# A change to a kernel

A Trainium2 kernel in raw Bass. Each change is traced through the code before it is run; then its result is given, and at the end why.

## The inputs

From the reference program:

~~~python
D_MODEL = 1024
BATCH = 1
SEQ = 1024
DEPTH = 1
DEC_BATCH = 8
DEC_SEQ = 4
PAST_LEN = 8192
PAGE_SIZE = 128
D_A = D_MODEL // 2
H_A = 4
DK = D_A // H_A
DV = D_A // H_A
D_B = D_MODEL - D_A
POOL_WINDOWS = (2, 4, 8, 16)
POOL_GROUP = D_B // len(POOL_WINDOWS)
POOL_HIST = max(POOL_WINDOWS) - 1
D_MIX = D_A + D_B
D_IN = 4 * D_A + D_B
CHUNK = 64
N_EXPERTS = 32
TOP_K = 4
D_FF = 1024
SWIGLU_LIMIT = 7.0
SWIGLU_ALPHA = 1.702
EPS = 1e-6
kernel_name = "hymba_hgrn2_pool_moe_adaln_step"
_drawn_inputs = setup_inputs
def setup_inputs(seed: int = 0) -> dict:
    key = jax.random.key(seed)
    ks = jax.random.split(key, 24)
    f32 = jnp.float32
    nrm = lambda k, shp, s: jax.random.normal(k, shp, f32) * s
    return {
        "x_prompt": nrm(ks[0], (BATCH, SEQ, D_MODEL), 1.0),
        "x_sample": nrm(ks[1], (DEC_BATCH, DEC_SEQ, D_MODEL), 1.0),
        "state_hgrn": nrm(ks[2], (DEPTH, DEC_BATCH, H_A, DK, DV), 0.5),
        "state_pool": nrm(ks[3], (DEPTH, DEC_BATCH, POOL_HIST, D_B), 1.0),
        "c_prompt": nrm(ks[4], (BATCH, D_MODEL), 1.0),
        "c_sample": nrm(ks[5], (DEC_BATCH, D_MODEL), 1.0),
        "w_ada": nrm(ks[6], (DEPTH, D_MODEL, 6 * D_MODEL), 0.5 * D_MODEL ** -0.5),
        "b_ada": nrm(ks[7], (DEPTH, 6 * D_MODEL), 0.02),
        "norm1": 1.0 + nrm(ks[8], (DEPTH, D_MODEL), 0.02),
        "norm2": 1.0 + nrm(ks[9], (DEPTH, D_MODEL), 0.02),
        "w_in": nrm(ks[10], (DEPTH, D_MODEL, D_IN), D_MODEL ** -0.5),
        "lower_bounds": nrm(ks[11], (DEPTH + 1, D_A), 0.5),
        "hgrn_norm": 1.0 + nrm(ks[12], (DEPTH, H_A, DV), 0.02),
        "w_pool": nrm(ks[13], (DEPTH, len(POOL_WINDOWS), POOL_GROUP, POOL_GROUP), POOL_GROUP ** -0.5),
        "pool_scale": 1.0 + nrm(ks[14], (DEPTH, D_B), 0.1),
        "w_out": nrm(ks[15], (DEPTH, D_MIX, D_MODEL), D_MIX ** -0.5),
        "w_router": nrm(ks[16], (DEPTH, D_MODEL, N_EXPERTS), D_MODEL ** -0.5),
        "b_router": nrm(ks[17], (DEPTH, N_EXPERTS), 0.01),
        "w_gu": nrm(ks[18], (DEPTH, N_EXPERTS, D_MODEL, 2 * D_FF), D_MODEL ** -0.5),
        "b_gu": nrm(ks[19], (DEPTH, N_EXPERTS, 2 * D_FF), 0.02),
        "w_down": nrm(ks[20], (DEPTH, N_EXPERTS, D_FF, D_MODEL), D_FF ** -0.5),
        "b_down": nrm(ks[21], (DEPTH, N_EXPERTS, D_MODEL), 0.02),
        "final_norm": 1.0 + nrm(ks[22], (D_MODEL,), 0.02),
    }
def setup_inputs(seed=0):
    import zlib
    import numpy as np
    out = dict(_drawn_inputs(seed))
    spreads = {}
    factors = {'norm1': 3.156,
     'norm2': 3.0,
     'hgrn_norm': 5.531,
     'b_router': 20.056,
     'b_gu': 8.0,
     'b_down': 42.403,
     'final_norm': 7.897}
    for name, (base, spread) in spreads.items():
        noise = np.random.default_rng([zlib.crc32(name.encode()), seed]).standard_normal(out[name].shape)
        drawn = base * np.exp(spread * noise) if base else spread * noise
        out[name] = __import__('jax').numpy.asarray(drawn.astype(out[name].dtype))
    for name, factor in factors.items():
        out[name] = (out[name] * factor).astype(out[name].dtype)
    return out
~~~

## The kernel

This version passes the check below. Parts that the changes do not touch are left out, as marked.

~~~python
from contextlib import ExitStack
import concourse.bass as bass
from concourse import mybir
F32 = mybir.dt.float32
F32R = mybir.dt.float32r
I32 = mybir.dt.int32
U32 = mybir.dt.uint32
ALU = mybir.AluOpType
ACT = mybir.ActivationFunctionType
AX = mybir.AxisListType.X
P = 128
D = 1024
KT = D // P
# ... lines 14 to 18 left out
NTOK = 1024
NB, TS = 8, 4
NS = NB * TS
TILES = NTOK // P
NT = NTOK + NS
NC = 1 + NB
MODS = 6
SH1, SC1, G1, SH2, SC2, G2 = range(MODS)
E = 32
TOPK = 4
FF = 1024
FT = FF // P
# ... lines 31 to 42 stand in the diff
    def __init__(self, nc, phase):
        super().__init__()
        self.nc, self.phase = nc, phase
    def __missing__(self, name):
        self[name] = self.nc.alloc_semaphore(f"{self.phase}_{name}")
        return self[name]
    def clear(self):
        self.nc.clear_and_free_semaphores(list(self.values()))
        self.nc.all_engine_barrier()
def first_tile(t):
    return isinstance(t, int) and t == 0
def modulation(nc, a, scratch):
    NP = MODS * D // 512
    BUF = 3
    s = Signals(nc, "ada")
    with ExitStack() as ctx:
        def sb(name, shape, dt=F32):
            return ctx.enter_context(nc.sbuf_tensor(name, shape, dt))
        wada = [sb(f"wada{j}", [P, KT, 512]) for j in range(BUF)]
# ... lines 62 to 64 left out
        sig = sb("sig", [NC, D])
        ident = sb("identa", [P, P])
        cT = sb("cT", [P, KT * NC])
        blank = sb("blank", [P, SLOTS // P, 2], I32)
        pt = ctx.enter_context(nc.psum_tensor("pt", [P, 512], F32))
# ... lines 70 to 73 left out
        def _(sp):
            sp.dma_start(c9[0:1, :], a["c_prompt"]).then_inc(s["c_in"], 16)
            sp.dma_start(c9[1:NC, :], a["c_sample"]).then_inc(s["c_in"], 16)
            with sp.Fori(0, NP // BUF) as i:
                for j in range(BUF):
# ... lines 79 to 82 left out
                    sp.dma_start(bada[j][:, :], a["b_ada"][0:1, cols].broadcast_to([NC, 512])).then_inc(s[f"b_in{j}"], 16)
        @block.gpsimd
        def _(pool):
            pool.memset(ident[:, :], 0.0).then_inc(s["ident0"], 1)
            pool.wait_ge(s["ident0"], 1)
            pool.affine_select(out=ident[:, :], in_=ident[:, :], compare_op=ALU.not_equal, fill=1.0,
                               base=0, pattern=[[-1, P]], channel_multiplier=1).then_inc(s["ident"], 1)
            pool.memset(blank[:, :, 0], 0)
            pool.iota(blank[:, :, 1], [[1, SLOTS // P]], base=NT * TOPK, channel_multiplier=SLOTS // P).then_inc(s["blank"], 1)
            pool.wait_ge(s["blank"], 1)
            pool.dma_start(scratch["slots"].rearrange("(p n) c -> p n c", p=P), blank[:, :, :]).then_inc(s["list_out"], 16)
# ... lines 94 to 139 left out
def mixing(nc, a, scratch, out, keep):
    s = Signals(nc, "mix")
    with ExitStack() as ctx:
        def sb(name, shape, dt=F32):
            return ctx.enter_context(nc.sbuf_tensor(name, shape, dt))
        probs, pdense = keep["probs"], keep["pdense"]
        ident = keep["ident"]
# ... lines 147 to 200 left out
        im = {n: sb("im_" + n, [P, E]) for n in ("m", "t", "cum", "le", "lem", "hot")}
        ic = sb("ic", [P, 16])
        tab_f = sb("tab_f", [ITEMS + 1, 3], I32)
# ... lines 204 to 208 left out
        pA, pB, pQ, pF, pV, pI, pG, pW = (ctx.enter_context(nc.psum_tensor(n, [P, 512], F32))
# ... lines 210 to 249 left out
                sp.sem_inc(s["met"], 1)
# ... lines 251 to 286 left out
        def pe_tile(pe, t, T, G, blocks, sample):
# ... lines 288 to 294 left out
            for half, bank in enumerate((pA, pB)):
                pe.wait_ge(s["h1"], 2 * t + half + 1)
                for c in range(4):
                    kt = half * 4 + c
# ... lines 299 to 366 left out
            else:
# ... lines 368 to 378 left out
                for j in range(NB):
                    bank = (pG, pF)[j % 2]
# ... lines 381 to 401 left out
            for half, bank in enumerate((pA, pB)):
                pe.wait_ge(s["h2"], 2 * t + half + 1)
                for c in range(4):
                    kt = half * 4 + c
# ... lines 406 to 531 left out
            dve.sem_inc(s["met"], 1)
# ... lines 533 to 570 left out
        def dve_tile(dve, t, T, G, blocks, sample):
# ... lines 572 to 608 left out
                dve.sem_inc(s["met"], 1)
# ... lines 610 to 644 left out
            if sample:
                for j in range(NB):
                    dve.wait_ge(s["S_s_mm"], j + 1)
                    bank = (pG, pF)[j % 2]
                    for m in range(H):
                        c = m * NS + j * TS + TS - 1
                        dve.scalar_tensor_tensor(out=S0[:, j, m, :], in0=S0[:, j, m, :], scalar=eb[:, c:c + 1],
                                                 in1=bank[:, m * P:(m + 1) * P], op0=ALU.mult, op1=ALU.add).then_inc(s["S_s"], 1)
            for j, bank in enumerate((pW, pQ)):
                dve.wait_ge(s["out_mm"], 2 * t + j + 1)
                cut = slice(j * 512, (j + 1) * 512)
                dve.tensor_tensor(h[0:T, cut], bank[0:T, :], gate1[0:T, cut], ALU.mult).then_inc(s["gated"], 1)
# ... lines 657 to 661 left out
            for half in range(2):
                cut = slice(half * 512, (half + 1) * 512)
                dve.scalar_tensor_tensor(out=h[0:T, cut], in0=x[0:T, cut], scalar=rs[0:T, 1:2], in1=mul2[0:T, cut], op0=ALU.mult, op1=ALU.mult).then_inc(s["h20"], 1)
                dve.wait_ge(s["h20"], 2 * t + half + 1)
                dve.tensor_tensor(h[0:T, cut], h[0:T, cut], add2[0:T, cut], ALU.add).then_inc(s["h2"], 1)
# ... lines 667 to 669 left out
        def _(dve):
            dve.sem_inc(s["h2_out"], 16)
            dve.sem_inc(s["slotc_free"], 1)
            dve.wait_ge(s["cnt"], 1)
# ... lines 674 to 680 left out
            dve.tensor_tensor(lbd[:, :], cols[:, 0:H], cols[:, H:2 * H], ALU.subtract).then_inc(s["lbd"], 1)
            dve.wait_ge(s["lb"], 1)
            dve.tensor_scalar(oml[:, :], lb[:, :], -1.0, 1.0, ALU.mult, ALU.add)
            dve.wait_ge(s["rows_in"], 16 * 9)
            dve.scalar_tensor_tensor(out=mul1[:, :], in0=mul1[:, :], scalar=1.0, in1=x[:, :], op0=ALU.add, op1=ALU.mult)
            dve.scalar_tensor_tensor(out=mul2[:, :], in0=mul2[:, :], scalar=1.0, in1=h[:, :], op0=ALU.add, op1=ALU.mult).then_inc(s["x_free"], 1)
# ... lines 687 to 689 left out
            with dve.Fori(1, TILES) as t:
                dve_tile(dve, t, P, P, BLOCKS, False)
            dve.wait_ge(s["rows_s"], 16 * (2 + 5 * NB))
            dve.scalar_tensor_tensor(out=mul1[0:NS, :], in0=mul1[0:NS, :], scalar=1.0, in1=x[0:NS, :], op0=ALU.add, op1=ALU.mult)
            dve.scalar_tensor_tensor(out=mul2[0:NS, :], in0=mul2[0:NS, :], scalar=1.0, in1=h[0:NS, :], op0=ALU.add, op1=ALU.mult).then_inc(s["rows_s_set"], 1)
            dve.wait_ge(s["rows_s_set"], 1)
            dve.memset(A[0:NS, 0:H * NS], 0.0)
            dve_tile(dve, TILES, NS, TS, BLOCKS_S, True)
            dve_route(dve, TILES, NS)
            M = ITEMS + 1
            dve.wait_ge(s["rank_used"], TILES + 1)
            cnt = pos
            dve.wait_ge(s["slotc"], TILES + 1)
            dve.tensor_tensor(cnt[:, :], slot0[:, :], region0[:, :], ALU.subtract).then_inc(s["im0"], 1)
# ... lines 704 to 711 stand in the diff
                step += 1
                dve.wait_ge(s["im0"], step)
            dve.tensor_tensor_scan(im["cum"][:, :], ones[:, 0:E], im["m"][:, :], 0.0, ALU.mult, ALU.add).then_inc(s["im1"], 1)
            dve.wait_ge(s["im1"], 1)
            dve.tensor_scalar(im["le"][0:M, :], im["cum"][0:M, :], iota_p[0:M, 0:1], None, ALU.is_le).then_inc(s["im1"], 1)
            dve.wait_ge(s["im1"], 2)
            dve.tensor_reduce(ic[0:M, 0:1], im["le"][0:M, :], AX, ALU.add)
            dve.tensor_tensor(im["lem"][0:M, :], im["le"][0:M, :], im["m"][0:M, :], ALU.mult).then_inc(s["im1"], 1)
            dve.wait_ge(s["im1"], 3)
            dve.tensor_reduce(ic[0:M, 1:2], im["lem"][0:M, :], AX, ALU.add)
            dve.tensor_scalar(im["hot"][0:M, :], iota_e[0:M, :], ic[0:M, 0:1], None, ALU.is_equal).then_inc(s["im1"], 1)
            dve.wait_ge(s["im1"], 4)
            dve.tensor_tensor(ic[0:M, 2:3], iota_p[0:M, 0:1], ic[0:M, 1:2], ALU.subtract)
            dve.tensor_tensor(im["hot"][0:M, :], im["hot"][0:M, :], cnt[0:M, :], ALU.mult).then_inc(s["im1"], 1)
            dve.wait_ge(s["im1"], 5)
            dve.tensor_reduce(ic[0:M, 3:4], im["hot"][0:M, :], AX, ALU.add)
            dve.tensor_scalar(ic[0:M, 4:5], ic[0:M, 2:3], float(ITEM), None, ALU.mult).then_inc(s["im1"], 1)
            dve.wait_ge(s["im1"], 6)
# ... lines 730 to 750 stand in the diff
            pool.sem_inc(s["met"], 1)
            for c in range(TOPK):
                pool.indirect_dma_start(scratch["slots"][:, :], bass.IndirectOffsetOnAxis(ap=slotc[0:T, c:c + 1], axis=0),
                                        entry[0:T, c, :], None).then_inc(s["listed"], 16)
        def pool_listed(pool, t):
            pool.wait_ge(s["listed"], 64 * t + 64)
            pool.sem_inc(s["slotc_free"], 1)
        def pool_tile(pool, t, T, G, blocks, sample):
            done = t + 1
            n = H * T
            if not first_tile(t):
                pool_route(pool, t - 1, P)
            pool.wait_ge(s["f"], done)
            pool.sem_inc(s["met"], 1)
            pool.tensor_scalar(k[:, 0:n], f[:, 0:n], -1.0, 1.0, ALU.mult, ALU.add).then_inc(s["k"], 1)
# ... lines 766 to 781 left out
            src = vxs if sample else vx[:, :, :].unsqueeze(2)
# ... lines 783 to 786 left out
            for g, w in enumerate(WINDOWS):
                sh = w // 2
                nw = width - sh
                dst = bufs[g % 2][:, 0:(H - g) * nb * nw].rearrange("p (h b t) -> p h b t", b=nb, t=nw)
# ... lines 791 to 793 left out
                pool.tensor_tensor(dst, c[:, :, :, sh:width], c[:, :, :, 0:nw], ALU.add).then_inc(s["win"], 1)
# ... lines 795 to 797 left out
                pool.tensor_tensor(d_out, dst[:, 0, :, nw - tt:nw], ic_v, ALU.mult).then_inc(s["mean"], 1)
                cur, width = dst, nw
            pool.wait_ge(s["mean"], 4 * t + 4)
            pool.tensor_tensor(pw1[:, 0:n].rearrange("p (h b t) -> p h b t", h=H, b=nb), wd[:, 0:n].rearrange("p (h b t) -> p h b t", h=H, b=nb),
                               src[:, :, :, HIST:HIST + tt], ALU.subtract).then_inc(s["pool_d"], 1)
            if not sample:
                pool.wait_ge(s["pool_d"], done)
                pool.sem_inc(s["met"], 1)
# ... lines 806 to 827 left out
        def _(pool):
# ... lines 829 to 873 left out
            pool.tensor_scalar(slot0[:, :], iota_e[:, :], float(REGION), 0.0, ALU.mult, ALU.add)
            pool.tensor_scalar(region0[:, :], iota_e[:, :], float(REGION), 0.0, ALU.mult, ALU.add)
            for g, w in enumerate(WINDOWS):
                last = pool.tensor_scalar(icnt[:, g, :], wd[:, 0:P], float(w), 1.0, ALU.min, ALU.mult)
            last.then_inc(s["cnt"], 1)
            pool.wait_ge(s["icnt_r"], 1)
            pool.engine_nop().then_inc(s["consts"], 1)
            pool.sem_inc(s["carried"], 1)
            def prompt_tile(t):
                pool_tile(pool, t, P, P, BLOCKS, False)
                pool.tensor_copy(vx[:, :, 0:HIST], vx[:, :, P:P + HIST]).then_inc(s["carried"], 1)
            prompt_tile(0)
            with pool.Fori(1, TILES) as t:
                prompt_tile(t)
            pool_tile(pool, TILES, NS, TS, BLOCKS_S, True)
            pool_route(pool, TILES, NS)
            pool.wait_ge(s["listed"], 64 * (TILES + 1))
# ... lines 891 to 1234 stand in the diff
        def sb(name, shape, dt=F32):
            return ctx.enter_context(nc.sbuf_tensor(name, shape, dt))
        def two(name, shape, dt=F32):
            return [sb(f"{name}{j}", shape, dt) for j in range(2)]
        s = Signals(nc, "cmb")
        probs, pdense, ident = keep["probs"], keep["pdense"], keep["ident"]
        gate2, gate2_s, fnorm = sb("gate2", [P, D]), sb("gate2_s", [NS, D]), sb("fnorm", [P, D])
        bdown = sb("bdown", [E, D])
        eps = sb("epsc", [P, 1])
        pr, pd, pT = two("pr", [P, TOPK]), two("pd", [P, E]), two("pT", [E, P])
        yk = two("yk", [P, TOPK, D])
        x1, acc, res, sq = two("x1c", [P, D]), two("acc", [P, D]), two("res", [P, D]), sb("sq", [P, D])
# ... lines 1247 to 1251 left out
        def all_tiles(eng, body, T_last=NS):
            with eng.Fori(0, PAIRS) as i:
                for u in range(2):
                    body(i, u, P, i * 2 + u, False)
# ... lines 1256 to 1273 left out
        def _(sp):
            sp.dma_start(gate2[:, :], scratch["mod"][0:1, G2 * D:].broadcast_to([P, D])).then_inc(s["rows"], 16)
            for j in range(NB):
                sp.dma_start(gate2_s[j * TS:(j + 1) * TS, :], scratch["mod"][1 + j:2 + j, G2 * D:].broadcast_to([TS, D])).then_inc(s["rows"], 16)
            sp.dma_start(fnorm[:, :], a["final_norm"].unsqueeze(0).broadcast_to([P, D])).then_inc(s["rows"], 16)
            sp.dma_start(bdown[:, :], a["b_down"][0]).then_inc(s["rows"], 16)
            def tile(i, u, T, t, sample):
                sp.wait_ge(s[f"sum{u}"], i + 1)
                rows = scratch["y"].rearrange("(t c) d -> t (c d)", c=TOPK)
                sp.dma_start(yk[u][0:T, :, :].rearrange("p c d -> p (c d)"), rows[NTOK:NT, :] if sample else rows[bass.ds(t * P, P), :]).then_inc(s[f"yk{u}"], 16)
                src = scratch["x1"][NTOK:NT, :] if sample else scratch["x1"][bass.ds(t * P, P), :]
                sp.dma_start(x1[u][0:T, :], src).then_inc(s[f"x1{u}"], 16)
# ... lines 1286 to 1311 left out
        def _(act):
# ... lines 1313 to 1317 left out
            def norm(i, u, T, t, sample):
# ... lines 1319 to 1324 left out
                dst = out["y_s"].rearrange("b t d -> (b t) d") if sample else out["y_p"][0, bass.ds(t * P, P), :]
# ... lines 1326 to 1356 left out
def build(nc, a, out):
    def dram(name, shape, dt=F32):
        return nc.dram_tensor(name, shape, dt, kind="Internal").ap()
    scratch = {
# ... lines 1361 to 1367 left out
    with ExitStack() as ctx:
        keep = {
            "probs": ctx.enter_context(nc.sbuf_tensor("probs", [P, TILES + 1, TOPK], F32)),
            "pdense": ctx.enter_context(nc.sbuf_tensor("pdense", [P, TILES + 1, E], F32)),
            "ident": ctx.enter_context(nc.sbuf_tensor("ident", [P, P], F32)),
# ... lines 1373 to 1394 left out
~~~

## The check

Each version is built for the chip and then run in the instruction-level simulator with its race detector on. The run must end, and the outputs must be finite and agree with the reference within bounds. A version can fail by a data race, a semaphore race, a deadlock, NaN or inf, wrong values, a read of memory that it has not written, or a refusal by the build. The simulator fills memory that was never written with NaN and refuses most reads of bytes that still belong to an earlier tile.

## Change 1, to the kernel above

~~~diff
--- before.py
+++ after.py
@@ -31,12 +31,12 @@
 LIMIT = 7.0
 ALPHA = 1.702
 EPS = 1e-6
-ITEM = 256
+ITEM = P
+TAIL = 0
 REGION = -(-NT // ITEM) * ITEM
 SLOTS = E * REGION
 ITEMS = E + NT * TOPK // ITEM
-SIZES = (128, 136, 144, 152, 160, 168, 176, 192, 208, 224, 256)
-IDLE = len(SIZES)
+IDLE = 1
 BLOCKS = (1, 2, 4, 8, 16, 32, 64)
 BLOCKS_S = (1, 2)
 class Signals(dict):
@@ -704,8 +704,8 @@
             dve.wait_ge(s["im0"], 1)
             dve.tensor_scalar(im["m"][:, :], cnt[:, :], 0.0, None, ALU.is_gt).then_inc(s["im0"], 1)
             step = 2
-            for c in range(1, REGION // ITEM):
-                dve.tensor_scalar(im["t"][:, :], cnt[:, :], float(c * ITEM), None, ALU.is_gt).then_inc(s["im0"], 1)
+            for c in range(1, -(-(NT - TAIL) // ITEM)):
+                dve.tensor_scalar(im["t"][:, :], cnt[:, :], float(c * ITEM + TAIL), None, ALU.is_gt).then_inc(s["im0"], 1)
                 step += 1
                 dve.wait_ge(s["im0"], step)
                 dve.tensor_tensor(im["m"][:, :], im["m"][:, :], im["t"][:, :], ALU.add).then_inc(s["im0"], 1)
@@ -730,21 +730,11 @@
             dve.tensor_tensor(ic[0:M, 5:6], ic[0:M, 3:4], ic[0:M, 4:5], ALU.subtract).then_inc(s["im1"], 1)
             dve.wait_ge(s["im1"], 7)
             dve.scalar_tensor_tensor(out=ic[0:M, 6:7], in0=ic[0:M, 0:1], scalar=float(REGION), in1=ic[0:M, 4:5], op0=ALU.mult, op1=ALU.add)
-            dve.tensor_scalar(ic[0:M, 7:8], ic[0:M, 0:1], float(E), float(IDLE), ALU.is_equal, ALU.mult)
-            dve.tensor_scalar(ic[0:M, 8:9], ic[0:M, 5:6], float(SIZES[0]), None, ALU.is_gt).then_inc(s["im1"], 1)
-            step = 8
-            for size in SIZES[1:-1]:
-                dve.wait_ge(s["im1"], step)
-                dve.tensor_tensor(ic[0:M, 7:8], ic[0:M, 7:8], ic[0:M, 8:9], ALU.add).then_inc(s["im1"], 1)
-                dve.wait_ge(s["im1"], step + 1)
-                dve.tensor_scalar(ic[0:M, 8:9], ic[0:M, 5:6], float(size), None, ALU.is_gt).then_inc(s["im1"], 1)
-                step += 2
-            dve.wait_ge(s["im1"], step)
-            dve.tensor_tensor(ic[0:M, 7:8], ic[0:M, 7:8], ic[0:M, 8:9], ALU.add).then_inc(s["im1"], 1)
-            dve.wait_ge(s["im1"], step + 1)
+            dve.tensor_scalar(ic[0:M, 7:8], ic[0:M, 0:1], float(E), float(IDLE), ALU.is_equal, ALU.mult).then_inc(s["im1"], 1)
+            dve.wait_ge(s["im1"], 8)
             dve.tensor_copy(tab_f[:, 0:1], ic[0:M, 7:8])
             dve.tensor_scalar(tab_f[:, 1:2], ic[0:M, 0:1], float(E - 1), None, ALU.min)
-            dve.tensor_scalar(tab_f[:, 2:3], ic[0:M, 6:7], float(SLOTS - ITEM), None, ALU.min).then_inc(s["items"], 1)
+            dve.tensor_scalar(tab_f[:, 2:3], ic[0:M, 6:7], float(SLOTS - ITEM - TAIL), None, ALU.min).then_inc(s["items"], 1)
         def pool_route(pool, t, T):
             done = t + 1
             pool.wait_ge(s["slotc"], done)
@@ -891,344 +881,277 @@
     s.clear()
 def experts(nc, a, scratch):
     s = Signals(nc, "moe")
-    UNITS, GU = FT + 4, FT
-    PIECES, RAW = UNITS // 2, 3
-    SPLIT, AHEAD, BANKS = 4, 3, 3
+    GRAINS, RING = 2 * KT, 8
+    ORDER = [(kt, b) for kt in range(4) for b in range(2)] + [(kt, b) for b in range(2) for kt in range(4, KT)]
+    FREED = [ORDER.index((kt, 1)) + 1 for kt in range(KT)]
+    DN = KT // 2
     with ExitStack() as ctx:
         def sb(name, shape, dt=F32):
             return ctx.enter_context(nc.sbuf_tensor(name, shape, dt))
         def ps(name):
             return ctx.enter_context(nc.psum_tensor(name, [P, 512], F32))
-        raw = [sb(f"raw{j}", [P, 2, KT, 256]) for j in range(RAW)]
-        hi = [sb(f"hi{j}", [P, 2, KT, P], F32R) for j in range(SPLIT)]
-        lo = [sb(f"lo{j}", [P, 2, KT, P], F32R) for j in range(SPLIT)]
+        raw = [sb(f"raw{c}", [P, 2, 1024]) for c in range(KT + DN)]
+        hi = [sb(f"hi{j}", [P, 2, 512], F32R) for j in range(RING)]
+        lo = [sb(f"lo{j}", [P, 2, 512], F32R) for j in range(RING)]
         table = sb("table", [1, (ITEMS + 1) * 3], I32)
         identm = sb("identm", [P, P])
-        idx = sb("idx", [P, 2, 2], I32)
+        bgu = sb("bgu", [2 * E, 2 * FF], F32R)
+        eye = sb("eye", [2 * E, E])
+        sel = sb("sel", [2 * E, P], F32R)
+        idx = sb("idx", [P, 2], I32)
         dest = sb("dest", [P, 2], I32)
-        xg = [sb(f"xg{m}", [P, D]) for m in range(2)]
-        xs = sb("xs", [P, KT, 2, ITEM], F32R)
-        brow = sb("brow", [2 * FT, P])
-        bcol = sb("bcol", [P, 2 * FT])
-        low = [[sb(f"low{j}{u}", [P, ITEM]) for u in range(2)] for j in range(2)]
-        gate, sig, up, glu, act1 = ([sb(f"{n}{j}", [P, ITEM]) for j in range(2)] for n in ("gatem", "sigm", "upm", "glum", "actm"))
-        acts = sb("acts", [P, FT, 2, ITEM], F32R)
-        yT = sb("yT", [P, KT, ITEM])
-        y = [sb(f"y{m}", [P, D]) for m in range(2)]
+        xg = sb("xg", [P, D])
+        xs = sb("xs", [P, KT, 2, P], F32R)
+        gate, sig, up = (sb(n, [P, 512]) for n in ("gatem", "sigm", "upm"))
+        act1 = sb("actm", [P, FF])
+        aT = sb("aT", [P, FT, P])
+        y = sb("y", [P, D])
+        pg = [[ps(f"pg{u}{b}") for b in range(2)] for u in range(2)]
+        py = [ps("py0"), ps("py1")]
         pt = [ps("pt0"), ps("pt1")]
-        pz = [[ps(f"pz{j}{u}").rearrange("p (h n) -> p h n", h=2) for u in range(2)] for j in range(BANKS)]
         block = ctx.enter_context(nc.Block())
-        gu_view = a["w_gu"][0].rearrange("e (k p) (u n) -> e u p k n", p=P, u=2)
-        dn_view = a["w_down"][0].rearrange("e (k p) (q n) -> e q p k n", p=P, n=256)
-        bgu_view = a["b_gu"][0].rearrange("e (j p) -> e j p", p=P)
+        gu_view = a["w_gu"][0].rearrange("e (k p) n -> e k p n", p=P)
+        dn_view = a["w_down"][0].rearrange("e (k p) n -> e p k n", p=P)
         def field(eng, i, c, top):
             return eng.value_load(table[0:1, bass.ds(i * 3 + c, 1)], min_val=0, max_val=top)
-        def per_class(eng, body):
+        def each_item(eng, body):
             with eng.Fori(0, ITEMS) as i:
                 cls = field(eng, i, 0, IDLE)
-                def choose(low, high):
-                    if high - low == 1:
-                        body(i, SIZES[low])
-                        return
-                    mid = (low + high) // 2
-                    with eng.If(cls < mid):
-                        choose(low, mid)
-                    with eng.Else():
-                        choose(mid, high)
                 with eng.If(cls < IDLE):
-                    choose(0, len(SIZES))
-        def raw_unit(k):
-            piece = raw[k // 2 % RAW]
-            if k < GU:
-                return piece[:, :, :, k % 2 * P:(k % 2 + 1) * P]
-            return piece[:, k % 2, :, :].rearrange("p k (u n) -> p u k n", u=2)
+                    body(i)
+        def grain(q):
+            kt, b = ORDER[q % GRAINS]
+            return raw[kt][:, :, b * 512:(b + 1) * 512]
         @block.sync
         def _(sp):
             sp.dma_start(table[:, :], scratch["table"].rearrange("i c -> (i c)").unsqueeze(0)).then_inc(s["table"], 16)
+            for half in range(2):
+                sp.dma_start(raw[KT + DN - 1][half * E:(half + 1) * E, :, :].rearrange("e u n -> e (u n)"), a["b_gu"][0]).then_inc(s["b_in"], 16)
             sp.wait_ge(s["table"], 16)
-            def load(e, q):
-                for u in range(2):
-                    src = (gu_view[bass.ds(e, 1), u, :, :, q * 256:(q + 1) * 256] if q < GU // 2
-                           else dn_view[bass.ds(e, 1), 2 * q - GU + u])
-                    sp.dma_start(raw[q % RAW][:, u, :, :], src.rearrange("o p k n -> (o p) k n")).then_inc(s[f"raw{q % RAW}"], 16)
-            def load_bias(e):
-                sp.dma_start(brow[:, :], bgu_view[bass.ds(e, 1)].rearrange("o j p -> (o j) p")).then_inc(s["brow"], 16)
-            def load_slots(item):
-                first = field(sp, item, 2, SLOTS - ITEM)
-                for m in range(2):
-                    sp.dma_start(idx[:, m, :], scratch["slots"][bass.ds(first + m * P, P), :]).then_inc(s["idx"], 16)
-            load_slots(0)
+            def load(e, c):
+                if c < KT:
+                    dst, src = raw[c][:, :, :].rearrange("p u n -> p (u n)"), gu_view[bass.ds(e, 1), c].rearrange("o p n -> (o p) n")
+                else:
+                    dst, src = raw[c][:, :, :], dn_view[bass.ds(e, 1), :, 2 * (c - KT):2 * (c - KT) + 2, :].rearrange("o p k n -> (o p) k n")
+                sp.dma_start(dst, src).then_inc(s[f"raw{c}"], 16)
             e0 = field(sp, 0, 1, E - 1)
-            load_bias(e0)
-            for q in range(RAW):
-                if q == 1:
-                    sp.wait_ge(s["xg"], 32)
-                load(e0, q)
+            for c in range(KT + DN):
+                if c == KT + DN - 1:
+                    sp.wait_ge(s["bgu"], 1)
+                load(e0, c)
             with sp.Fori(0, ITEMS) as i:
-                cls = field(sp, i, 0, IDLE)
+                cls = field(sp, i + 1, 0, IDLE)
                 with sp.If(cls < IDLE):
-                    e = field(sp, i, 1, E - 1)
                     e_next = field(sp, i + 1, 1, E - 1)
-                    for q in range(RAW, PIECES + RAW):
-                        sp.wait_ge(s["lo"], i * UNITS + 2 * (q - RAW) + 2)
-                        load(e if q < PIECES else e_next, q % PIECES)
-                        if q == RAW + 1:
-                            sp.wait_ge(s["dest"], i + 1)
-                            load_slots(i + 1)
-                        if q == RAW:
-                            sp.wait_ge(s["bcol_ps"], i + 1)
-                            load_bias(e_next)
-                    with sp.If(field(sp, i + 1, 0, IDLE) == IDLE):
-                        for j in range(RAW):
-                            sp.wait_ge(s[f"raw{j}"], i * 64 + 96)
-                        sp.sem_inc(s["met"], 1)
+                    for c in range(KT + DN):
+                        if c < KT:
+                            sp.wait_ge(s["gu_done"], i * GRAINS + FREED[c])
+                        elif c < KT + DN - 1:
+                            sp.wait_ge(s["dn_done"], i * (DN - 1) + c - KT + 1)
+                        else:
+                            sp.wait_ge(s["y_mm1"], i + 1)
+                        load(e_next, c)
         @block.gpsimd
         def _(pool):
             pool.memset(identm[:, :], 0.0).then_inc(s["ident0"], 1)
             pool.wait_ge(s["ident0"], 1)
             pool.affine_select(out=identm[:, :], in_=identm[:, :], compare_op=ALU.not_equal, fill=1.0,
                                base=0, pattern=[[-1, P]], channel_multiplier=1).then_inc(s["ident"], 1)
-            def gather(item, m):
-                pool.wait_ge(s["idx"], item * 32 + 32)
+            pool.wait_ge(s["table"], 16)
+            def load_slots(item):
+                first = field(pool, item, 2, SLOTS - ITEM)
+                pool.dma_start(idx[:, :], scratch["slots"][bass.ds(first, P), :]).then_inc(s["idx"], 16)
+            def gather(item):
+                pool.wait_ge(s["idx"], item * 16 + 16)
                 pool.sem_inc(s["met"], 1)
-                pool.indirect_dma_start(xg[m][:, :], None, scratch["h2"][:, :],
-                                        bass.IndirectOffsetOnAxis(ap=idx[:, m, 0:1], axis=0)).then_inc(s["xg"], 16)
-            def item(i, n):
-                for j in range(GU + 1):
-                    if j < GU:
-                        c = j % 2
-                        pool.wait_ge(s["read"], i * UNITS + j + 1 + BANKS)
-                        pool.sem_inc(s["met"], 1)
-                        pool.tensor_scalar(up[c][:, 0:n], up[c][:, 0:n], -LIMIT, LIMIT, ALU.max, ALU.min).then_inc(s["clip"], 1)
-                        pool.wait_ge(s["sig"], i * GU + j + 1)
-                        pool.tensor_tensor(glu[c][:, 0:n], gate[c][:, 0:n], sig[c][:, 0:n], ALU.mult).then_inc(s["glu"], 1)
-                    if j:
-                        c = j - 1
-                        pool.wait_ge(s["ahi"], i * GU + c + 1)
-                        pool.tensor_tensor(acts[:, c, 1, 0:n], act1[c % 2][:, 0:n], acts[:, c, 0, 0:n].bitcast(F32), ALU.subtract).then_inc(s["alo"], 1)
-                    if j == 1:
-                        pool.wait_ge(s["y_out"], i * 32 + 32)
-                        pool.sem_inc(s["y_free"], 1)
-                        pool.wait_ge(s["x_ps"], i * 4 + 4)
-                        pool.sem_inc(s["met"], 1)
-                        pool.tensor_copy(dest[:, :], idx[:, :, 1]).then_inc(s["dest"], 1)
-                    if j in (3, 4):
-                        gather(i + 1, j - 3)
+                pool.indirect_dma_start(xg[:, :], None, scratch["h2"][:, :],
+                                        bass.IndirectOffsetOnAxis(ap=idx[:, 0:1], axis=0)).then_inc(s["xg"], 16)
+            load_slots(0)
+            gather(0)
+            pool.dma_start(dest[:, :], scratch["slots"][0:P, :]).then_inc(s["y_out"], 16)
+            def item(i):
+                pool.wait_ge(s["y_out"], i * 16 + 16)
+                pool.wait_ge(s["xg"], i * 16 + 16)
+                pool.sem_inc(s["met"], 1)
+                pool.tensor_copy(dest[:, :], idx[:, :]).then_inc(s["dest"], 1)
                 pool.wait_ge(s["dest"], i + 1)
-                pool.wait_ge(s["y0"], 2 * i + 3)
-                pool.wait_ge(s["y1"], 2 * i + 3)
+                load_slots(i + 1)
+                pool.wait_ge(s["x_ps"], i * 2 + 2)
+                gather(i + 1)
+                pool.wait_ge(s["y0"], i + 2)
+                pool.wait_ge(s["y1"], i + 2)
                 pool.sem_inc(s["met"], 1)
-                for m, rows in enumerate((min(P, n), n - P)):
-                    if rows > 0:
-                        pool.indirect_dma_start(scratch["y"][:, :], bass.IndirectOffsetOnAxis(ap=dest[0:rows, m:m + 1], axis=0),
-                                                y[m][0:rows, :], None, bounds_check=NT * TOPK - 1, oob_is_err=False)\
-                            .then_inc(s["y_out"], 32 if n <= P else 16)
+                pool.indirect_dma_start(scratch["y"][:, :], bass.IndirectOffsetOnAxis(ap=dest[:, 1:2], axis=0),
+                                        y[:, :], None, bounds_check=NT * TOPK - 1, oob_is_err=False).then_inc(s["y_out"], 16)
                 with pool.If(field(pool, i + 1, 0, IDLE) == IDLE):
-                    pool.wait_ge(s["y_out"], i * 32 + 64)
+                    pool.wait_ge(s["y_out"], i * 16 + 32)
+                    pool.wait_ge(s["xg"], i * 16 + 32)
                     pool.sem_inc(s["met"], 1)
-            pool.wait_ge(s["table"], 16)
-            for m in range(2):
-                gather(0, m)
-            pool.dma_start(dest[:, :], scratch["slots"][0:P, :]).then_inc(s["y_out"], 32)
-            pool.sem_inc(s["alo"], 2)
-            per_class(pool, item)
+            each_item(pool, item)
         @block.tensor
         def _(pe):
-            def transpose_rows(item, g):
-                m, half = g // 2, g % 2
-                if g == 0:
-                    pe.wait_ge(s["xg"], item * 32 + 32)
-                    if not first_tile(item):
-                        pe.wait_ge(s["y0"], 2 * item - 1)
-                        pe.wait_ge(s["y1"], 2 * item - 1)
-                elif g > 1:
-                    pe.wait_ge(s["xlo"], item * 4 + g - 1)
+            def transpose_rows(item, half):
+                if half == 0:
+                    pe.wait_ge(s["xg"], item * 16 + 16)
+                else:
+                    pe.wait_ge(s["xlo"], item * 2 + 1)
                 for c in range(4):
-                    last = pe.transpose(pt[half][:, c * P:(c + 1) * P], xg[m][:, (half * 4 + c) * P:(half * 4 + c + 1) * P], identm[:, :])
+                    last = pe.transpose(pt[1][:, c * P:(c + 1) * P], xg[:, (half * 4 + c) * P:(half * 4 + c + 1) * P], identm[:, :])
                 last.then_inc(s["x_ps"], 1)
-            def transpose_bias(item):
-                pe.wait_ge(s["brow"], item * 16 + 16)
-                pe.wait_ge(s["xlo"], item * 4 + 3)
-                pe.sem_inc(s["met"], 1)
-                pe.transpose(pt[0][:, 0:2 * FT], brow[:, :], identm[0:2 * FT, 0:2 * FT]).then_inc(s["bcol_ps"], 1)
-            def product(k, u, kt, moving, n):
-                bank, wh, wl = pz[k % BANKS][u], hi[k % SPLIT][:, u, kt, :], lo[k % SPLIT][:, u, kt, :]
-                both = lambda: pe.matmul(bank[:, :, 0:n], wh, moving[:, kt, :, 0:n], start=(kt == 0), stop=(kt == KT - 1))
-                if kt == 0:
-                    both()
-                last = pe.matmul(bank[:, 0, 0:n], wl, moving[:, kt, 0, 0:n], start=False, stop=False)
-                return both() if kt else last
-            def transpose_y(i, n, half):
-                pe.wait_ge(s["read"], i * UNITS + GU + 2 * half + 2 + BANKS)
-                pe.wait_ge(s["y0"], 2 * i + 2) if half else pe.wait_ge(s["bcol"], i + 2)
-                pe.wait_ge(s["y1"], 2 * i + 2) if half else pe.wait_ge(s["xlo"], i * 4 + 8)
-                for m, rows in enumerate((min(P, n), n - P)):
-                    if rows > 0:
-                        for c in range(4):
-                            bank, at = (pt[m], c * P) if n > P else (pt[c // 2], c % 2 * P)
-                            last = pe.transpose(bank[0:rows, at:at + P], yT[:, half * 4 + c, m * P:m * P + rows], identm[:, :])
-                last.then_inc(s["y_ps"], 1)
-            def item(i, n):
-                for k in range(UNITS):
-                    if k == 0:
-                        pe.wait_ge(s["xlo"], i * 4 + 4)
-                    if k == GU:
-                        transpose_rows(i + 1, 0)
+            def transpose_act(i, b):
+                pe.wait_ge(s["act"], i * 2 + b + 1)
+                for c in range(4):
+                    last = pe.transpose(pt[0][:, c * P:(c + 1) * P], act1[:, (b * 4 + c) * P:(b * 4 + c + 1) * P], identm[:, :])
+                last.then_inc(s["aT_ps"], 1)
+            def down(i, kt, n):
+                return pe.matmul(py[n][:, :], aT[:, kt, :], raw[KT + kt // 2][:, kt % 2, n * 512:(n + 1) * 512],
+                                 start=(kt == 0), stop=(kt == KT - 1))
+            def item(i):
+                for q, (kt, b) in enumerate(ORDER):
+                    if kt == 0:
+                        if b == 0:
+                            pe.wait_ge(s["sel"], i + 1)
+                            pe.wait_ge(s["xlo"], i * 2 + 2)
+                        pe.wait_ge(s["up"], i * 2 + 1 + b)
+                        for u in range(2):
+                            pe.matmul(pg[u][b][:, :], sel[:, :], bgu[:, u * FF + b * 512:u * FF + (b + 1) * 512], start=True, stop=False)
+                    pe.wait_ge(s["lo"], i * GRAINS + q + 1)
+                    wh, wl = hi[q % RING], lo[q % RING]
+                    for u in range(2):
+                        pe.matmul(pg[u][b][:, :], xs[:, kt, 0, :], wh[:, u, :], start=False, stop=False)
+                        pe.matmul(pg[u][b][:, :], xs[:, kt, 0, :], wl[:, u, :], start=False, stop=False)
+                    for u in range(2):
+                        last = pe.matmul(pg[u][b][:, :], xs[:, kt, 1, :], wh[:, u, :], start=False, stop=(kt == KT - 1))
+                    last.then_inc(s["gu_done"], 1)
+                transpose_act(i, 0)
+                transpose_rows(i + 1, 0)
+                pe.wait_ge(s["aT"], i * 2 + 1)
+                pe.wait_ge(s["y0"], i + 1)
+                pe.wait_ge(s["y1"], i + 1)
+                for kt in range(KT - 2):
+                    if kt % 2 == 0:
+                        pe.wait_ge(s[f"raw{KT + kt // 2}"], i * 16 + 16)
+                    if kt == 2:
+                        transpose_act(i, 1)
+                    if kt == 3:
                         transpose_rows(i + 1, 1)
-                        pe.wait_ge(s["alo"], i * GU + GU)
-                    pe.wait_ge(s["lo"], i * UNITS + k + 1)
-                    pe.wait_ge(s["read"], i * UNITS + k + 1)
-                    moving = xs if k < GU else acts
-                    if k == GU:
-                        steps = [(u, kt) for u in range(2) for kt in range(KT - 2)] + [(u, kt) for kt in (KT - 2, KT - 1) for u in range(2)]
-                    else:
-                        steps = [(u, kt) for u in range(2) for kt in range(KT)]
-                    for at, (u, kt) in enumerate(steps):
-                        if k == GU and u == 0 and kt >= KT - 2:
-                            pe.wait_ge(s["alo"], i * GU + kt + 3)
-                        last = product(k, u, kt, moving, n)
-                    last.then_inc(s["unit_mm"], 1)
-                    if k == GU:
-                        transpose_rows(i + 1, 2)
-                        transpose_rows(i + 1, 3)
-                    if k == GU + 1:
-                        transpose_bias(i + 1)
-                    if k == GU + 2:
-                        transpose_y(i, n, 0)
-                transpose_y(i, n, 1)
+                    if kt == 4:
+                        pe.wait_ge(s["aT"], i * 2 + 2)
+                    for n in range(2):
+                        last = down(i, kt, n)
+                    if kt % 2:
+                        last.then_inc(s["dn_done"], 1)
+                pe.wait_ge(s[f"raw{KT + DN - 1}"], i * 16 + 16)
+                for n in range(2):
+                    for kt in (KT - 2, KT - 1):
+                        last = down(i, kt, n)
+                    last.then_inc(s[f"y_mm{n}"], 1)
             pe.wait_ge(s["ident"], 1)
             pe.wait_ge(s["table"], 16)
-            pe.sem_inc(s["unit_mm"], 1)
-            for g in range(4):
-                transpose_rows(0, g)
-            transpose_bias(0)
-            per_class(pe, item)
+            for half in range(2):
+                transpose_rows(0, half)
+            pe.wait_ge(s["bgu"], 1)
+            each_item(pe, item)
         @block.scalar
         def _(act):
-            def split_hi(i, k):
-                kk = k % UNITS
-                q = kk // 2
-                act.wait_ge(s[f"raw{q % RAW}"], (i + k // UNITS) * 64 + q // RAW * 32 + 32)
-                if k >= AHEAD:
-                    act.wait_ge(s["unit_mm"], i * UNITS + k - AHEAD + 1)
-                act.activation(hi[kk % SPLIT][:, :, :, :], raw_unit(kk), ACT.Copy).then_inc(s["hi"], 1)
-            def rows_hi(item, g):
-                m, half = g // 2, g % 2
-                act.wait_ge(s["x_ps"], item * 4 + g + 1)
-                act.activation(xs[:, half * 4:half * 4 + 4, 0, m * P:(m + 1) * P], pt[half][:, :].rearrange("p (k t) -> p k t", k=4), ACT.Copy).then_inc(s["xhi"], 1)
-            def act_hi(i, n, j):
-                act.wait_ge(s["act"], i * GU + j + 1)
-                act.activation(acts[:, j, 0, 0:n], act1[j % 2][:, 0:n], ACT.Copy).then_inc(s["ahi"], 1)
-            def y_out(i, n, half):
-                act.wait_ge(s["y_ps"], 2 * i + half + 1)
-                if half == 0:
-                    act.wait_ge(s["y_free"], i + 1)
-                w = 512 if n > P else 256
-                act.activation(y[0][0:min(P, n), half * 512:half * 512 + w], pt[0][0:min(P, n), 0:w], ACT.Copy).then_inc(s["y0"], 1)
-            def item(i, n):
-                for k in range(UNITS):
-                    c = k % 2
-                    if k == GU:
-                        act_hi(i, n, GU - 1)
-                        rows_hi(i + 1, 0)
-                        rows_hi(i + 1, 1)
-                    if k == GU + 1:
-                        rows_hi(i + 1, 2)
-                        rows_hi(i + 1, 3)
-                    if k == UNITS - 1:
-                        y_out(i, n, 0)
-                    act.wait_ge(s["unit_mm"], i * UNITS + k + 2)
-                    act.wait_ge(s["read"], i * UNITS + k - 1 + BANKS)
-                    for u in range(2):
-                        part, to = pz[k % BANKS][u][:, 1, 0:n], low[c][u][:, 0:n]
-                        if k < GU:
-                            act.activation(to, part, ACT.Identity, bias=bcol[:, u * FT + k:u * FT + k + 1]).then_inc(s[f"low{u}"], 1)
-                        else:
-                            act.activation(to, part, ACT.Copy).then_inc(s[f"low{u}"], 1)
-                    if k != GU - 1:
-                        split_hi(i, k + AHEAD)
-                    if k < GU:
-                        act.wait_ge(s["gate"], i * GU + k + 1)
-                        act.activation(sig[c][:, 0:n], gate[c][:, 0:n], ACT.Sigmoid, scale=ALPHA).then_inc(s["sig"], 1)
-                    if 1 <= k < GU:
-                        act_hi(i, n, k - 1)
-                    if k == GU - 1:
-                        split_hi(i, k + AHEAD)
-                y_out(i, n, 1)
+            def split_hi(i, q):
+                kt, b = ORDER[q % GRAINS]
+                act.wait_ge(s[f"raw{kt}"], (i + q // GRAINS) * 16 + 16)
+                if q >= RING:
+                    act.wait_ge(s["gu_done"], i * GRAINS + q - RING + 1)
+                act.activation(hi[q % RING][:, :, :], grain(q), ACT.Copy).then_inc(s["hi"], 1)
+            def rows_hi(item, half):
+                act.wait_ge(s["x_ps"], item * 2 + half + 1)
+                act.activation(xs[:, half * 4:half * 4 + 4, 0, :], pt[1][:, :].rearrange("p (k t) -> p k t", k=4), ACT.Copy).then_inc(s["xhi"], 1)
+            def squash(i, b):
+                act.wait_ge(s["gate"], i * 2 + b + 1)
+                act.activation(sig[:, :], gate[:, :], ACT.Sigmoid, scale=ALPHA).then_inc(s["sig"], 1)
+            def act_cols(i, b):
+                act.wait_ge(s["aT_ps"], i * 2 + b + 1)
+                act.activation(aT[:, b * 4:b * 4 + 4, :], pt[0][:, :].rearrange("p (k t) -> p k t", k=4), ACT.Copy).then_inc(s["aT"], 1)
+            def item(i):
+                for q in range(RING, GRAINS):
+                    split_hi(i, q)
+                squash(i, 0)
+                for q in range(3):
+                    split_hi(i, GRAINS + q)
+                act_cols(i, 0)
+                squash(i, 1)
+                rows_hi(i + 1, 0)
+                split_hi(i, GRAINS + 3)
+                act_cols(i, 1)
+                rows_hi(i + 1, 1)
+                for q in range(4, RING):
+                    split_hi(i, GRAINS + q)
+                act.wait_ge(s["y_mm0"], i + 1)
+                act.wait_ge(s["y_out"], i * 16 + 16)
+                act.activation(y[:, 0:512], py[0][:, :], ACT.Copy).then_inc(s["y0"], 1)
             act.sem_inc(s["y0"], 1)
+            act.wait_ge(s["b_in"], 32)
+            act.activation(bgu[:, :], raw[KT + DN - 1][0:2 * E, :, :].rearrange("e u n -> e (u n)"), ACT.Copy).then_inc(s["bgu_hi"], 1)
             act.wait_ge(s["table"], 16)
-            for g in range(4):
-                rows_hi(0, g)
-            for k in range(AHEAD):
-                split_hi(0, k)
-            act.wait_ge(s["bcol"], 1)
-            per_class(act, item)
+            for half in range(2):
+                rows_hi(0, half)
+            for q in range(RING):
+                split_hi(0, q)
+            each_item(act, item)
         @block.vector
         def _(dve):
-            def split_lo(i, k):
-                kk = k % UNITS
-                dve.wait_ge(s["hi"], i * UNITS + k + 1)
-                dve.tensor_tensor(lo[kk % SPLIT][:, :, :, :], raw_unit(kk), hi[kk % SPLIT][:, :, :, :].bitcast(F32), ALU.subtract).then_inc(s["lo"], 1)
-            def rows_lo(item, g):
-                m, half = g // 2, g % 2
-                dve.wait_ge(s["xhi"], item * 4 + g + 1)
-                def part(h):
-                    return xs[:, half * 4:half * 4 + 4, h, m * P:(m + 1) * P]
-                dve.tensor_tensor(part(1), pt[half][:, :].rearrange("p (k t) -> p k t", k=4), part(0).bitcast(F32), ALU.subtract).then_inc(s["xlo"], 1)
-            def bias_cols(item):
-                dve.wait_ge(s["bcol_ps"], item + 1)
-                dve.tensor_copy(bcol[:, :], pt[0][:, 0:2 * FT]).then_inc(s["bcol"], 1)
-                dve.wait_ge(s["bcol"], item + 1)
-            def finish(i, n, j):
-                dve.wait_ge(s["clip"], i * GU + j + 1)
-                dve.wait_ge(s["glu"], i * GU + j + 1)
-                dve.wait_ge(s["alo"], i * GU + j + 1)
-                dve.scalar_tensor_tensor(out=act1[j % 2][:, 0:n], in0=up[j % 2][:, 0:n], scalar=1.0, in1=glu[j % 2][:, 0:n],
+            def split_lo(i, q):
+                dve.wait_ge(s["hi"], i * GRAINS + q + 1)
+                dve.tensor_tensor(lo[q % RING][:, :, :], grain(q), hi[q % RING][:, :, :].bitcast(F32), ALU.subtract).then_inc(s["lo"], 1)
+            def rows_lo(item, half):
+                dve.wait_ge(s["xhi"], item * 2 + half + 1)
+                dve.tensor_tensor(xs[:, half * 4:half * 4 + 4, 1, :], pt[1][:, :].rearrange("p (k t) -> p k t", k=4),
+                                  xs[:, half * 4:half * 4 + 4, 0, :].bitcast(F32), ALU.subtract).then_inc(s["xlo"], 1)
+            def swiglu(i, b):
+                dve.wait_ge(s["gu_done"], i * GRAINS + (GRAINS - 4 if b == 0 else GRAINS))
+                if b:
+                    dve.wait_ge(s["act"], i * 2 + 1)
+                dve.tensor_scalar(gate[:, :], pg[0][b][:, :], LIMIT, None, ALU.min).then_inc(s["gate"], 1)
+                dve.tensor_scalar(up[:, :], pg[1][b][:, :], -LIMIT, LIMIT, ALU.max, ALU.min).then_inc(s["up"], 1)
+                dve.wait_ge(s["sig"], i * 2 + b + 1)
+                dve.tensor_tensor(gate[:, :], gate[:, :], sig[:, :], ALU.mult).then_inc(s["glu"], 1)
+                dve.wait_ge(s["glu"], i * 2 + b + 1)
+                dve.wait_ge(s["up"], i * 2 + b + 3)
+                dve.scalar_tensor_tensor(out=act1[:, b * 512:(b + 1) * 512], in0=up[:, :], scalar=1.0, in1=gate[:, :],
                                          op0=ALU.add, op1=ALU.mult).then_inc(s["act"], 1)
-            def y_out(i, n, half):
-                dve.wait_ge(s["y_ps"], 2 * i + half + 1)
-                if half == 0:
-                    dve.wait_ge(s["y_free"], i + 1)
-                if n > P:
-                    dve.tensor_copy(y[1][0:n - P, half * 512:(half + 1) * 512], pt[1][0:n - P, :]).then_inc(s["y1"], 1)
-                else:
-                    dve.tensor_copy(y[0][0:n, half * 512 + 256:(half + 1) * 512], pt[1][0:n, 0:256]).then_inc(s["y1"], 1)
-            def item(i, n):
-                for k in range(UNITS):
-                    if k == GU:
-                        finish(i, n, GU - 1)
-                        rows_lo(i + 1, 0)
-                        rows_lo(i + 1, 1)
-                    if k == GU + 1:
-                        rows_lo(i + 1, 2)
-                        rows_lo(i + 1, 3)
-                    if k == GU + 2:
-                        bias_cols(i + 1)
-                    if k == UNITS - 1:
-                        y_out(i, n, 0)
-                    c, gu = k % 2, k < GU
-                    bank0, bank1 = pz[k % BANKS]
-                    to0, to1 = (gate[c], up[c]) if gu else (yT[:, 2 * (k - GU), :], yT[:, 2 * (k - GU) + 1, :])
-                    dve.wait_ge(s["low0"], i * UNITS + k + 1)
-                    dve.tensor_tensor(to0[:, 0:n], bank0[:, 0, 0:n], low[c][0][:, 0:n], ALU.add).then_inc(s["add0"], 1)
-                    dve.wait_ge(s["low1"], i * UNITS + k + 1)
-                    dve.tensor_tensor(to1[:, 0:n], bank1[:, 0, 0:n], low[c][1][:, 0:n], ALU.add).then_inc(s["read"], 1)
-                    if gu:
-                        dve.wait_ge(s["add0"], i * UNITS + k + 1)
-                        dve.tensor_scalar(gate[c][:, 0:n], gate[c][:, 0:n], LIMIT, None, ALU.min).then_inc(s["gate"], 1)
-                    if 1 <= k < GU:
-                        finish(i, n, k - 1)
-                    split_lo(i, k + AHEAD - 1)
-                y_out(i, n, 1)
-            dve.sem_inc(s["read"], BANKS)
+            def select(item):
+                e = field(dve, item, 1, E - 1)
+                dve.tensor_copy(sel[:, :].unsqueeze(1), eye[:, bass.ds(e, 1)].unsqueeze(2).broadcast_to([2 * E, 1, P])).then_inc(s["sel"], 1)
+            def item(i):
+                for q in range(RING, GRAINS):
+                    split_lo(i, q)
+                swiglu(i, 0)
+                for q in range(2):
+                    split_lo(i, GRAINS + q)
+                swiglu(i, 1)
+                rows_lo(i + 1, 0)
+                split_lo(i, GRAINS + 2)
+                split_lo(i, GRAINS + 3)
+                rows_lo(i + 1, 1)
+                for q in range(4, RING):
+                    split_lo(i, GRAINS + q)
+                select(i + 1)
+                dve.wait_ge(s["y_mm1"], i + 1)
+                dve.wait_ge(s["y_out"], i * 16 + 16)
+                dve.tensor_copy(y[:, 512:1024], py[1][:, :]).then_inc(s["y1"], 1)
             dve.sem_inc(s["y1"], 1)
+            dve.sem_inc(s["up"], 2)
+            dve.wait_ge(s["ident"], 1)
+            for half in range(2):
+                dve.tensor_copy(eye[half * E:(half + 1) * E, :], identm[half * E:(half + 1) * E, half * E:(half + 1) * E])
+            dve.engine_nop().then_inc(s["eye"], 1)
+            dve.wait_ge(s["eye"], 1)
+            dve.wait_ge(s["bgu_hi"], 1)
+            dve.tensor_tensor(bgu[E:2 * E, :], raw[KT + DN - 1][E:2 * E, :, :].rearrange("e u n -> e (u n)"), bgu[E:2 * E, :].bitcast(F32), ALU.subtract).then_inc(s["bgu"], 1)
             dve.wait_ge(s["table"], 16)
-            for g in range(4):
-                rows_lo(0, g)
-            for k in range(AHEAD - 1):
-                split_lo(0, k)
-            bias_cols(0)
-            per_class(dve, item)
+            select(0)
+            for half in range(2):
+                rows_lo(0, half)
+            for q in range(RING):
+                split_lo(0, q)
+            each_item(dve, item)
     s.clear()
 def combination(nc, a, scratch, out, keep):
     with ExitStack() as ctx:
~~~

### Trace

1. Hunks in order.
   - Constants: ITEM 128, TAIL 0, IDLE 1, and REGION, SLOTS and ITEMS derived anew.
   - Item counting: the threshold loop over `im["m"]`, `im["t"]` and `im0`.
   - Table build: `ic` columns 7 and 8, `im1`, and the clamp in `tab_f`.
   - `experts`: new buffers (12 `raw`, 8 `hi`, 8 `lo`, `bgu`, `eye`, `sel`, single `xg`, `y`, `aT`), banks `pg`, `py`, `pt`, and new bodies on all five engines, with semaphores `raw{c}`, `gu_done`, `dn_done`, `y_mm0/1`, `hi`, `lo`, `up`, `sel`, `aT`, `idx`, `dest`, `y_out`.

2. Constants. REGION = 9*128 = 1152, SLOTS = 36864, ITEMS = 32+33 = 65, so M = 66, within 128 partitions. The sum of ceil(cnt/128) is at most 65, so row 65 of the table is always idle. The loop `range(1, 9)` tests 128 to 1024, and a count of 1056 gives 9 items, which is right.

3. Table. `im1` reaches 7 with the `ic` column 5 subtraction, and the `is_equal` line makes it 8, matching `wait_ge(s["im1"], 8)`. The column 6 write precedes it in the same VectorE FIFO. A row whose expert count is 32 gets class 1 = IDLE. Its first slot clamps to 36736, which `field(..., SLOTS - ITEM)` permits.

4. Space. raw 12*8192 = 98304; hi and lo 32768 each; together 163840. Table 792, identm 512, bgu 8192, eye 128, sel 512, idx and dest 16, xg 4096, xs 8192, gate/sig/up 6144, act1 4096, aT 4096, y 4096 bring it to 204712. The three visible kept tensors add 1808, giving 206520 against about 212,800. PSUM takes 4+2+2 = 8 banks of 2 KiB. Both fit as far as the printed lines show.

5. Bias path: does `sel` pick the right rows? `eye` holds two copies of a 32x32 identity, so `sel` has ones on rows e and 32+e. `bgu` rows 0 to 31 hold the rounded part and rows 32 to 63 the remainder; the subtraction reads both inputs from partition 32. The K=64 matmul with `start=True` then opens each `pg[u][b]` group, and every later matmul in it has `start=False`. `raw[11]` is refilled only after `wait_ge(s["bgu"], 1)`. That closes it.

6. PSUM reuse. `up` starts at 2. PE waits for 2i+1 (b=0) and 2i+2 (b=1), which are the totals after `swiglu(i-1, b)`. `swiglu(i,0)` waits for 16i+12, and (7,0) is position 11 of ORDER, so bank b=0 is complete. `pt[0]` is rewritten in `transpose_act(i,1)` only after `aT` 2i+1; `pt[1]` is guarded by `xlo`. `py` is guarded by `y0` and `y1` at i+1.

7. Ring. `split_hi(i,8)` waits for `gu_done` 16i+1, which frees slot 0. `lo` follows `hi`, so it inherits that wait. FREED is [2,4,6,8,13,14,15,16], and each value covers the second grain of its `raw` tensor. `dn_done` rises 3 per item (kt = 1, 3, 5), matching `i*(DN-1)+c-KT+1`.

8. Pool, first trip. `y_out` 16 and `xg` 16 are met, dest is copied, and idx is reloaded only after `dest` 1. `gather(1)` waits for `x_ps` 2 and `idx` 32. The scatter waits for `y0` and `y1` at 2, raised after the pre-increment of 1 by the item-0 copies. One transfer per semaphore is in flight, so a full count is sound. This closes.

9. Loads against consumers, first trip. The prologue puts 16 on each `raw{c}`. ACT in item 0 takes grains 8 to 15 (raw4 to raw7 at 16), then `split_hi(0,16)`, which waits for `raw0` at (0+1)*16+16 = 32. SP iteration 0 reads `field(sp, i + 1, 0, IDLE)`. If item 1 is active, it waits for `gu_done` 2 and loads raw0, making 32. The middle trip i=20 is alike: the wait is for 352, and iteration 20 delivers 22*16 = 352 when item 21 is active.

10. Last active trip. Let N be the number of active items, and i = N-1. ACT enters the body because `each_item` tests `field(eng, i, 0, IDLE)` for its own i. The body has no test of the next item: `for q in range(3): split_hi(i, GRAINS + q)` always runs and waits for `raw0` >= (N-1+1)*16+16 = 16N+16.
    SP has added 16 in the prologue and 16 in each of iterations 0 to N-2, so 16N. In iteration N-1 its class read is table row N, which is idle, and `with sp.If(cls < IDLE)` skips all twelve loads. Later iterations read idle rows as well. With N = 65, row 65 is idle by step 2, so the case cannot be avoided by the data.

11. Can anything else raise `raw0`? The only increments are `.then_inc(s[f"raw{c}"], 16)` inside `load`, called from the prologue and under that If. The bias load uses `b_in`. So ACT stays at `split_hi(N-1,16)`. `hi` stops at 16N, DVE after `swiglu(N-1,0)` waits in `split_lo` for 16N+1, and `swiglu(N-1,1)` never comes. PE then waits for the second `act`, and Pool waits for `y0` at N+1. Nothing breaks the wait.

12. Could the removed path have covered this? The old SP gate used the class of item i and then fetched `e_next` even for an idle successor. The new consumers still prefetch unconditionally, as do `gather(i+1)` and `select(i+1)`, while SP alone gates on i+1. The mismatch is real, and off by exactly one set of loads.

13. Weighing. Values, banks, operand shapes and the other handshakes closed on the printed lines; the left-out lines of `build` cannot supply a `raw0` increment. The certain event on every schedule is that ScalarE waits for 16N+16 on a semaphore that ends at 16N during the last active expert item. The forecast is a hang.

Verdict before the run: it deadlocks (chance of passing: 3 in 100).

### Result

The version deadlocked.

~~~text
DeadlockException: Deadlock detected!
simulate(): machine quiescent with 6 timeline(s) still parked — deadlock:
  The program has branches, so an instruction said to be still to come may never run.
  Core 0: ACT is stuck at I-3157 (RegisterAlu, just before kernel.py:1062): moe_raw0 (Sem102) is 784 and must be >= 800. Everything found on this core that adds to it has run; SP I-2572 (DMACopy, kernel.py:936) is the last in program order.
  Core 0: PE is stuck at I-3011 (EventSemaphore, just before kernel.py:1007): moe_aT (Sem134) is 96 and must be >= 97. ACT I-3171 (Activation, kernel.py:1071) adds 1 on each pass of its loop, and ACT is stuck in that loop at I-3157; 1 more instruction would add to it.
  Core 0: DVE is stuck at I-3337 (TensorTensor, kernel.py:1102): moe_hi (Sem138) is 784 and must be >= 785. ACT I-3107 (Activation, kernel.py:1062) adds 1 on each pass of its loop, and ACT is stuck in that loop at I-3157; 15 more instructions would add to it.
  Core 0: SP is stuck at I-3432 (EventSemaphore): barrier_Pool_Activation_PE_DVE_SP_release (Sem97) is 0 and must be >= 1. PL I-3435 (EventSemaphore, just before kernel.py:50) would add 4, but comes 16 instructions after I-2766, where PL is stuck; 2 more instructions would add to it.
  Core 0: PL is stuck at I-2766 (EventSemaphore, just before kernel.py:984): moe_y0 (Sem126) is 49 and must be >= 50. ACT I-3213 (Activation, kernel.py:1088) adds 1 on each pass of its loop, and ACT is stuck in that loop at I-3157.
~~~

## Trying a fix

Step 10 found this fault. With N = 49, `moe_raw0` stays at 784 = 16*49, while ScalarE's `split_hi(48, 16)` needs 800. The other parked compute engines follow from it. SP must load for every active item and drain the last set before the semaphores are cleared.

~~~diff
--- before.py
+++ after.py
@@ -941,5 +941,5 @@
                 load(e0, c)
             with sp.Fori(0, ITEMS) as i:
-                cls = field(sp, i + 1, 0, IDLE)
+                cls = field(sp, i, 0, IDLE)
                 with sp.If(cls < IDLE):
                     e_next = field(sp, i + 1, 1, E - 1)
@@ -952,4 +952,8 @@
                             sp.wait_ge(s["y_mm1"], i + 1)
                         load(e_next, c)
+                    with sp.If(field(sp, i + 1, 0, IDLE) == IDLE):
+                        for c in range(KT + DN):
+                            sp.wait_ge(s[f"raw{c}"], i * 16 + 32)
+                        sp.sem_inc(s["met"], 1)
         @block.gpsimd
         def _(pool):
~~~

Iteration 48 now brings every `raw{c}` to 800, which ScalarE needs and the new drain counts: 48*16+32. The idle row's expert is clamped to 31, so its address is valid. No consumer waits for the last loads of `raw4` to `raw11`; the drain keeps them from outliving the block. Space is unchanged. The remaining risk is a fault in the last item's tail or in values, which the hang hid. Chance of passing: 88 in 100.

The patched version passed the check.

The run confirms that gating SP on item i cures the deadlock; the patched version was not run on a chip. The drain was not tested alone, so its need is not proven. What is given up is the change's skipping of the last reload: all twelve transfers are issued, though only `raw0` to `raw3` are read. Testing item i + 1 before the prefetching `split_hi` and `split_lo` is another place to mend.

## Why change 1 failed

An engine that prefetches for i + 1 unconditionally needs a producer that issues at least the loads it waits for, on every trip in which it waits. The rule follows from the code's counting waits, which no other instruction can satisfy. Before the change SP tested item i, as its consumers did, and fetched even for an idle successor. A chip would hang too, since every `load` that would raise the semaphore further is skipped.

The trace in hindsight. The forecast was right. Steps 9 and 10 decided it, and the run of the patched version bears them out.

Step 11 is false in "PE then waits for the second `act`". PE stops earlier, at `aT` i*2+1 = 97, because ScalarE never reached `act_cols(i, 0)`.



Step 11's values for `hi` (16N = 784) and `y0` (N+1 = 50) agree with the message. The space and PSUM doubts are settled for the build, since the program was built and run. The lines that store `tab_f` to `scratch["table"]` are left out, so the idle row N of step 10 rests in part on them; the 784 in the message agrees with it.

To carry over. When a producer's loop gate is moved from item i to item i + 1, count for the last active item each semaphore that the other engines still wait on while prefetching i + 1, and check that the producer issues at least those loads.
